# A change to a kernel

A Trainium2 kernel in raw Bass. Each change is traced through the code before it is run; then its result is given, and at the end why.

## The inputs

From the reference program:

~~~python
D_MODEL = 1024
BATCH = 1
SEQ = 256
DEPTH = 2
N_MIXERS = 2
N_ATTN_LAYERS = (DEPTH + 1) // 2
N_GDN_LAYERS = DEPTH // 2
D_FF = 2816
NORM_EPS = 1e-6
ATTN_Q_HEADS = 16
ATTN_KV_HEADS = 4
ATTN_HEAD_DIM = 64
ATTN_GROUP = ATTN_Q_HEADS // ATTN_KV_HEADS
WINDOW = 128
ATTN_BLOCK = 128
ROPE_DIM = ATTN_HEAD_DIM // 4
ROPE_THETA = 500000.0
ATTN_Q_W = ATTN_Q_HEADS * ATTN_HEAD_DIM
ATTN_KV_W = ATTN_KV_HEADS * ATTN_HEAD_DIM
ATTN_IN = ATTN_Q_W + 2 * ATTN_KV_W
GDN_HEADS = 8
GDN_DK = 128
GDN_DV = 128
GDN_CONV = 4
GDN_CHUNK = 64
GDN_QK_W = GDN_HEADS * GDN_DK
GDN_V_W = GDN_HEADS * GDN_DV
GDN_CONV_W = 2 * GDN_QK_W + GDN_V_W
GDN_IN = GDN_CONV_W + GDN_V_W + 2 * GDN_HEADS
kernel_name = "hybrid_swa_sink_gdn_macaron"
_drawn_inputs = setup_inputs
def setup_inputs(seed: int = 0) -> dict:
    key = jax.random.key(seed)
    ks = jax.random.split(key, 24)
    f32 = jnp.float32
    def nrm(k, shape, fan_in):
        return jax.random.normal(k, shape, f32) * (fan_in ** -0.5)
    def gain(k, shape):
        return 1.0 + 0.05 * jax.random.normal(k, shape, f32)
    x = jax.random.normal(ks[0], (BATCH, SEQ, D_MODEL), f32)
    positions = (jnp.arange(SEQ, dtype=jnp.int32)[None, :]
                 + jax.random.randint(ks[1], (BATCH, 1), 0, 4096, dtype=jnp.int32))
    dt = jnp.exp(jax.random.uniform(ks[17], (N_GDN_LAYERS, GDN_HEADS), f32, np.log(1e-3), np.log(1e-1)))
    return {
        "x": x,
        "positions": positions,
        "ffn1_norm": gain(ks[2], (DEPTH, D_MODEL)),
        "ffn1_w_gate_up": nrm(ks[3], (DEPTH, D_MODEL, 2 * D_FF), D_MODEL),
        "ffn1_w_down": nrm(ks[4], (DEPTH, D_FF, D_MODEL), D_FF),
        "mix_norm": gain(ks[5], (DEPTH, D_MODEL)),
        "ffn2_norm": gain(ks[6], (DEPTH, D_MODEL)),
        "ffn2_w_gate_up": nrm(ks[7], (DEPTH, D_MODEL, 2 * D_FF), D_MODEL),
        "ffn2_w_down": nrm(ks[8], (DEPTH, D_FF, D_MODEL), D_FF),
        "attn_w_in": nrm(ks[9], (N_ATTN_LAYERS, D_MODEL, ATTN_IN), D_MODEL),
        "attn_b_in": 0.02 * jax.random.normal(ks[10], (N_ATTN_LAYERS, ATTN_IN), f32),
        "attn_sinks": jax.random.normal(ks[11], (N_ATTN_LAYERS, ATTN_Q_HEADS), f32),
        "attn_w_out": nrm(ks[12], (N_ATTN_LAYERS, ATTN_Q_W, D_MODEL), ATTN_Q_W),
        "attn_b_out": 0.02 * jax.random.normal(ks[13], (N_ATTN_LAYERS, D_MODEL), f32),
        "gdn_w_in": nrm(ks[14], (N_GDN_LAYERS, D_MODEL, GDN_IN), D_MODEL),
        "gdn_conv_w": nrm(ks[15], (N_GDN_LAYERS, GDN_CONV, GDN_CONV_W), GDN_CONV),
        "gdn_A_log": jnp.log(jax.random.uniform(ks[16], (N_GDN_LAYERS, GDN_HEADS), f32, 1.0, 16.0)),
        "gdn_dt_bias": dt + jnp.log(-jnp.expm1(-dt)),
        "gdn_norm_w": gain(ks[18], (N_GDN_LAYERS, GDN_DV)),
        "gdn_w_out": nrm(ks[19], (N_GDN_LAYERS, GDN_V_W, D_MODEL), GDN_V_W),
        "final_norm": gain(ks[20], (D_MODEL,)),
    }
def setup_inputs(seed=0):
    import zlib
    import numpy as np
    out = dict(_drawn_inputs(seed))
    spreads = {}
    factors = {'gdn_norm_w': 2.681}
    for name, (base, spread) in spreads.items():
        noise = np.random.default_rng([zlib.crc32(name.encode()), seed]).standard_normal(out[name].shape)
        drawn = base * np.exp(spread * noise) if base else spread * noise
        out[name] = __import__('jax').numpy.asarray(drawn.astype(out[name].dtype))
    for name, factor in factors.items():
        out[name] = (out[name] * factor).astype(out[name].dtype)
    return out
~~~

## The kernel

This version passes the check below. Parts that the changes do not touch are left out, as marked.

~~~python
from contextlib import ExitStack
import numpy as np
import concourse.bass as bass
from concourse import mybir
ALU = mybir.AluOpType
ACT = mybir.ActivationFunctionType
F32 = mybir.dt.float32
F32R = mybir.dt.float32r
BF16 = mybir.dt.bfloat16
I32 = mybir.dt.int32
AX = mybir.AxisListType.X
P = 128
D = 1024
SEQ = 256
TT = SEQ // P
KT = D // P
DFF = 2816
FC = 256
NCH = DFF // FC
# ... lines 20 to 24 left out
HQ, HKV, DH = 16, 4, 64
# ... lines 26 to 29 left out
GH, DK = 8, 128
HG = 4
NG = GH // HG
CONV = 4
LEVELS = [2, 4, 8, 16, 32, 64]
GU_UNITS = 2 * NCH
DOWN_UNITS = DFF // (2 * P)
FFN_UNITS = GU_UNITS + DOWN_UNITS
ATT_IN_UNITS, OUT_UNITS = 6, D // (2 * P)
GDN_IN_UNITS = 4 * NG * 2
U_FFN = [0] * 4
# ... lines 41 to 45 left out
U_GDN = U_FFN[2] + FFN_UNITS
# ... lines 47 to 77 left out
FILL_NO = [FIRST_FILLS + n + (2 if items[-1] + 2 > Q_STEP else 0) for n, items in enumerate(FILLS)]
OUTS = [(c, t) for c in range(2) for t in range(TT)]
OUT_LAST = [max(i for i, (t1, p) in enumerate(ITEMS) if t1 == t and p // HALF_PAIRS == c) for c, t in OUTS]
OUT_PV = [ITEM_FILL[i] + 1 for i in OUT_LAST]
# ... lines 82 to 92 stand in the diff
PI_BELOW = 3.1415925
INV_FREQ = THETA ** (-np.arange(0, 2 * ROT, 2, dtype=np.float32) / (2 * ROT))
def build(nc, x, positions, ffn1_norm, ffn1_w_gate_up, ffn1_w_down, mix_norm, ffn2_norm,
# ... lines 96 to 98 left out
    with ctx:
        def sb(name, shape, dt=F32, where=ctx):
            return where.enter_context(nc.sbuf_tensor(name, shape, dt))
        def sem(name):
            return ctx.enter_context(nc.semaphore(name))
# ... lines 104 to 110 left out
        y_sb = sb("y_sb", [P, TT, D])
        ident = sb("ident", [P, P])
# ... lines 113 to 159 left out
        with ExitStack() as gdn_mem:
            g_oT_hi = sb("g_oT_hi", [P, KT, SEQ], F32R, gdn_mem)
            g_oT_lo = sb("g_oT_lo", [P, KT, SEQ], F32R, gdn_mem)
            cT = [sb(f"{n}_T", [P, HG, SEQ], F32, gdn_mem) for n in "qkv"]
            v_beta = sb("v_beta", [P, TT, HG, DK], F32, gdn_mem)
            k_dec = sb("k_dec", [P, HG, DK], F32, gdn_mem)
            k_w = sb("k_w", [P, HG, DK], F32, gdn_mem)
            ident_g = sb("ident_g", [P, P], BF16, gdn_mem)
            future = sb("future", [P, P], BF16, gdn_mem)
# ... lines 169 to 175 stand in the diff
            sc = sb("sc", [P, 14, TT, HG], F32, gdn_mem)
            head_vec = sb("head_vec", [P, 3, GH], F32, gdn_mem)
            sb("to_grid_2", [P, 88], F32, gdn_mem)
            with ExitStack() as early:
                wba_hi = sb("wba_hi", [P, KT, P], F32R, early)
                wba_lo = sb("wba_lo", [P, KT, P], F32R, early)
                ba_T = sb("ba_T", [P, SEQ], F32, early)
# ... lines 183 to 192 stand in the diff
        ACC = [(6, 7), (0, 1)]
        GATE_UP = [(6, 7), (0, 1), (2, 3)]
# ... lines 195 to 197 left out
        part_loaded = [[sem(f"part_loaded{u}_{j}") for j in range(4)] for u in range(FIRST)]
# ... lines 199 to 205 left out
        x_loaded = [[sem(f"x_loaded{t}_{half}") for half in range(2)] for t in range(TT)]
# ... lines 207 to 227 left out
        hT_lo_ready = sem("hT_lo_ready")
# ... lines 229 to 254 left out
        ba_psum = sem("ba_psum")
        ba_ready = sem("ba_ready")
# ... lines 257 to 262 left out
        z_silu = sem("z_silu")
        z_ready = sem("z_ready")
        g_fill = sem("g_fill")
        g_evac_act = sem("g_evac_act")
# ... lines 267 to 273 left out
        X_odd = sem("X_odd")
# ... lines 275 to 279 left out
        A_ready = sem("A_ready")
        Aqk_ready = sem("Aqk_ready")
# ... lines 282 to 292 stand in the diff
        W_ready = sem("W_ready")
        S_psum = sem("S_psum")
# ... lines 295 to 303 left out
        y_ready = [[sem(f"y_ready{t}_{half}") for half in range(2)] for t in range(TT)]
        out_stored = sem("out_stored")
        def rounds(eng, f, body):
            if f == 0:
                body(0)
            with eng.Fori(1 if f == 0 else 0, (NCH - 1) // 2) as i:
                body(i)
        def wait_split(eng, u0, i=0):
            eng.wait_ge(split_ready, u0 + 1 + 4 * i)
# ... lines 313 to 319 stand in the diff
        def raw_wait(u0, i):
            return 32 * (u0 // RING + (0 if u0 % RING < FIRST else 1)) + 32 * i
        @block.sync
        def _(sp):
# ... lines 324 to 389 left out
            for t in range(TT):
                for half in range(2):
                    at = slice(half * BANK, (half + 1) * BANK)
                    if (t, half) != (1, 0):
                        sp.wait_ge(y_ready[t][half], 1)
                        sp.dma_start(out[0, t * P:(t + 1) * P, at], y_sb[:, t, at]).then_inc(out_stored, 16)
            sp.wait_ge(out_stored, 16 * 2 * TT)
        @block.gpsimd
        def _(pool):
            steps = [0]
            def after(ins):
                steps[0] += 1
                ins.then_inc(pool_step, 1)
                pool.wait_ge(pool_step, steps[0])
            after(pool.memset(ident[:], 0.0))
            pool.affine_select(ident[:], ident[:], pattern=[[-1, P]], compare_op=ALU.not_equal, fill=1.0,
                               base=0, channel_multiplier=1).then_inc(ident_ready, 1)
# ... lines 407 to 415 left out
            pool.affine_select(score_mask[:, 1, :], score_mask[:, 1, :], pattern=[[-1, P]],
                               compare_op=ALU.is_ge, fill=MASKED, base=0,
                               channel_multiplier=1).then_inc(a_mask, 1)
# ... lines 419 to 446 left out
            pool.wait_ge(unit_done, U_GDN)
# ... lines 448 to 452 left out
            after(pool.memset(upper[:], 1.0))
            pool.affine_select(future[:], future[:], pattern=[[-1, P]], compare_op=ALU.is_ge, fill=-MASKED,
                               base=0, channel_multiplier=1)
            pool.affine_select(upper[:], upper[:], pattern=[[1, P]], compare_op=ALU.is_ge, fill=0.0,
                               base=0, channel_multiplier=-1)
            after(pool.memset(level1[:], 0.0))
            for b in LEVELS:
                pool.memset(level[b][:], 1.0)
# ... lines 461 to 485 stand in the diff
                                       norm_w[:].unsqueeze(1).broadcast_to([P, HG, DK]),
                                       ALU.mult).then_inc(z_ready, 1)
            pool.wait_ge(rstd_ready, RSTD_FINAL + 1)
            pool.wait_ge(xw_ready, 2)
            pool.tensor_scalar(y_sb[:, 0, BANK:D], y_sb[:, 0, BANK:D], rstd[:, 0:1], None,
                               ALU.mult).then_inc(y_ready[0][1], 1)
        @block.scalar
        def _(act):
            def split_hi(u0, i=0):
                act.wait_ge(raw_loaded[u0 % RING], raw_wait(u0, i))
                if u0 >= RING:
                    act.wait_ge(unit_done, u0 - RING + 1 + 4 * i)
                act.activation(w_hi[u0 % RING][:], w_raw[u0 % RING][:], ACT.Copy).then_inc(hi_ready, 1)
            def parts_hi(u0):
                for j in range(4):
                    act.wait_ge(part_loaded[u0][j], 16)
                    at = slice(j * BANK, (j + 1) * BANK)
                    act.activation(w_hi[u0][:, at], w_raw[u0][:, at], ACT.Copy).then_inc(
# ... lines 504 to 509 left out
            def enter_hi(e, ns=range(4)):
                for n in ns:
                    t, half = quarters(e)[n]
                    act.wait_ge(xT_psum, 4 * e + n + 1)
                    for j in range(4):
                        kt = 4 * half + j
                        z = act.activation(xT_hi[:, kt, t * P:(t + 1) * P],
                                           bank[ENTER_BANKS[t] + half][:, j * P:(j + 1) * P], ACT.Copy,
                                           scale=norm_cols[:, norm_col(e, kt):norm_col(e, kt) + 1])
                    z.then_inc(xT_hi_ready, 1)
            def hT_hi_part(f, j, i):
                act.wait_ge(hT_psum, NCH * f + j + 1 + 2 * i)
                act.activation(hT_hi[:, bass.ds((j + 2 * i) * BANK, BANK)], bank[4 + j % 2][:],
                               ACT.Copy).then_inc(hT_hi_ready, 1)
            def gate_chunk(f, j, i, before):
                u, c = U_FFN[f] + 2 * j, NCH * f + j
                act.wait_ge(unit_done, u + 2 + 4 * i)
                for t in range(TT):
                    if c >= 2 or looped(i):
                        act.wait_ge(h_ready, 2 * (c - 2) + t + 1 + 4 * i)
                    act.activation(silu_g[j % 2][:, t, :], bank[gu_banks(j)[t]][:, 0:FC], ACT.Silu,
# ... lines 531 to 537 stand in the diff
                if f == 0:
                    enter_hi(e, range(1, 3))
                    parts_hi(1)
# ... lines 541 to 547 left out
                if f == 3:
                    act.wait_ge(unit_done, U_FFN[3])
                    act.dma_start(final_w[:], final_norm.rearrange("(o n) -> o n", o=1).broadcast_to([P, D])
                                  ).then_inc(final_loaded, 16)
                root(RSTD_FFN[f])
                act.wait_ge(rstd_ready, RSTD_FFN[f])
                gate_chunk(f, 0, 0, False)
                if f == 0:
# ... lines 556 to 562 stand in the diff
                    if u + GU_UNITS + d + RING < U_END:
                        split_hi(u + GU_UNITS + d + RING)
                    if d == 0:
                        hT_hi_part(f, NCH - 1, 0)
            for n, w in enumerate([ffn1_norm, mix_norm, ffn2_norm]):
# ... lines 568 to 572 left out
            act.activation(norm_cols[:], bank[7][:, 0:NORM_ROWS], ACT.Copy).then_inc(cols_ready, 1)
            act.wait_ge(cols_ready, 1)
            act.wait_ge(xT_psum, 1)
            for j in range(4):
                act.activation(xT_hi[:, j, 0:P], bank[FIRST_BANKS[j]][:, 0:P], ACT.Copy,
                               scale=norm_cols[:, norm_col(0, j):norm_col(0, j) + 1]).then_inc(
# ... lines 579 to 581 left out
                act.activation(w_hi[0][:, at], w_raw[0][:, at], ACT.Copy).then_inc(first_hi if j < 3 else hi_ready, 1)
# ... lines 583 to 585 left out
            act.dma_start(b_in[:], attn_b_in[0:1, :].broadcast_to([P, 3 * BANK])).then_inc(a_loaded, 16)
            act.dma_start(b_out[:], attn_b_out[0:1, :].broadcast_to([P, D])).then_inc(a_loaded, 16)
            act.dma_start(sink[:], attn_sinks[0:1, :].broadcast_to([P, HQ])).then_inc(a_loaded, 16)
# ... lines 589 to 597 left out
            def att_evac(f, dst, src):
                act.wait_ge(a_fill, f + 1)
                act.activation(dst, src, ACT.Copy).then_inc(a_evac, 1)
# ... lines 601 to 612 left out
            for s in range(STEPS + 1):
                if s < len(ITEMS):
# ... lines 615 to 620 left out
                    for h in range(2):
                        act.activation(pr[:, h, 0:keys], bank[6 + s % 2][:, h * keys:(h + 1) * keys], ACT.Exp,
                                       scale=DH ** -0.5, bias=sm_nmax[:, s, h:h + 1], accum_out=sm_sum[:, s, h:h + 1])
# ... lines 624 to 633 left out
                for n, (c, t) in enumerate(OUTS):
                    if s == OUT_STEP[n]:
                        act.wait_ge(pv_done, OUT_PV[n])
                        act.activation(a_oT_hi[:, 4 * c:4 * c + 4, t * P:(t + 1) * P],
                                       bank[2 * c + t][:].rearrange("p (k n) -> p k n", k=4),
                                       ACT.Copy).then_inc(o_hi_ready, 1)
# ... lines 640 to 651 left out
            act.wait_ge(unit_done, U_GDN)
            act.dma_start(wba[:], gdn_w_in[0].rearrange("(t p) n -> p t n", p=P)[:, :, 4 * D:4 * D + 2 * GH]
                          ).then_inc(g_loaded, 16)
            act.dma_start(head_vec[:, 0, :], gdn_A_log[0:1, :].broadcast_to([P, GH])).then_inc(g_loaded, 16)
            act.dma_start(head_vec[:, 1, :], gdn_dt_bias[0:1, :].broadcast_to([P, GH])).then_inc(g_loaded, 16)
            act.dma_start(norm_w[:], gdn_norm_w[0:1, :].broadcast_to([P, DK])).then_inc(g_loaded, 16)
# ... lines 658 to 660 left out
            act.activation(wba_hi[:, :, 0:2 * GH], wba[:], ACT.Copy).then_inc(wba_hi_ready, 1)
            def conv(g, part, meanwhile=None):
                n = 4 * g + part
                act.wait_ge(unit_done, U_GDN + 2 * n + 2)
# ... lines 665 to 679 left out
            def squares(g, f, row, signal):
                t = f % 2
                act.wait_ge(g_fill, FILLS_G * g + f + 1)
# ... lines 683 to 686 left out
            def g_copy(g, f, dst):
                act.wait_ge(g_fill, FILLS_G * g + f + 1)
                act.activation(dst, bank[4 + f % 2][:].rearrange("p (h n) -> p h n", h=HG),
                               ACT.Copy).then_inc(g_evac_act, 1)
            def copy(ready, value, dst, b, signal):
                act.wait_ge(ready, value)
                act.activation(dst, bank[b][:].rearrange("p (h n) -> p h n", h=HG), ACT.Copy).then_inc(signal, 1)
            for g in range(NG):
                def b_and_a():
                    act.wait_ge(ba_psum, 1)
                    act.activation(ba_T[:], bank[6][:, 0:SEQ], ACT.Copy).then_inc(ba_ready, 1)
                def k_scaled():
                    act.wait_ge(k_scales, g + 1)
                    for h in range(HG):
                        z = act.activation(k_dec[:, h, :], bank[4][:, h * DK:(h + 1) * DK], ACT.Copy,
                                           scale=gates[:, 4, 0, HG * g + h:HG * g + h + 1])
                    z.then_inc(g_evac_k, 1)
                    for h in range(HG):
                        z = act.activation(k_w[:, h, :], bank[5][:, h * DK:(h + 1) * DK], ACT.Copy,
# ... lines 706 to 712 stand in the diff
                    act.activation(gates[:, 7], gates[:, 0], ACT.Exp, scale=-1.0).then_inc(gate_act, 1)
                    act.activation(gates[:, 8], gates[:, 6], ACT.Exp).then_inc(gate_act, 1)
# ... lines 715 to 721 left out
                for t in range(TT):
                    squares(g, t, 0, g_evac_act)
                for t in range(TT):
                    act.wait_ge(decay_diff, TT * g + t + 1)
                    act.activation(Lm[t][:], Lm[t][:], ACT.Exp, scale=-1.0).then_inc(decay_exp, 1)
                act.activation(spare[:], norm_cols[:, 0:1], ACT.Sqrt)
                for t in range(TT):
                    squares(g, FILL_K + t, 1, kq_ssq)
# ... lines 730 to 737 stand in the diff
                        act.wait_ge(O_final, TT * g)
                    act.activation(y_sb[:, t, 0:HG * DK].rearrange("p (h n) -> p h n", h=HG), bank[t][:].rearrange("p (h n) -> p h n", h=HG),
# ... lines 740 to 755 stand in the diff
                act.activation(spare[:], norm_cols[:, 0:1], ACT.Sqrt)
                copy(U_psum, TT * g + 2, Y[1][:], U_BANK[1], U_ready)
                for t in range(TT):
                    act.wait_ge(O_ready, TT * g + t + 1)
                    for h in range(HG):
                        z = act.activation(AT[t][:, h, :], Lm[t][:, h, :], ACT.Square, accum_out=sc[:, 8, t, h:h + 1])
                    z.then_inc(O_ssq, 1)
                act.wait_ge(o_inv, g + 1)
                act.activation(sc[:, 7], sc[:, 11], ACT.Sqrt).then_inc(o_root, 1)
                split_hi(U_GDN + 8 * g + 10)
                for t in range(TT):
                    act.wait_ge(g_fill, FILLS_G * g + FILL_O + t + 1)
                    act.activation(g_oT_hi[:, HG * g:HG * (g + 1), t * P:(t + 1) * P],
                                   bank[4 + t][:].rearrange("p (h n) -> p h n", h=HG),
                                   ACT.Copy).then_inc(o_hi_ready, 1)
# ... lines 771 to 779 left out
            def final_scale(t, half):
# ... lines 781 to 783 left out
                act.activation(y_sb[:, t, at], y_sb[:, t, at], ACT.Copy,
                               scale=rstd[:, t:t + 1]).then_inc(y_ready[t][half], 1)
# ... lines 786 to 794 left out
            act.dma_start(out[0, P:2 * P, 0:BANK], y_sb[:, 1, 0:BANK]).then_inc(out_stored, 16)
        @block.vector
        def _(dve):
            steps = [0]
            def after(ins):
                steps[0] += 1
                ins.then_inc(vec_step, 1)
                dve.wait_ge(vec_step, steps[0])
            def split_lo(u0, i=0):
                dve.wait_ge(hi_ready, u0 + 1 + 4 * i)
                dve.tensor_tensor(w_lo[u0 % RING][:], w_raw[u0 % RING][:], w_hi[u0 % RING][:].bitcast(F32),
                                  ALU.subtract).then_inc(split_ready, 1)
            def parts_lo(u0):
                for j in range(4):
# ... lines 809 to 813 left out
                    dve.tensor_tensor(w_lo[u0][:, at], w_raw[u0][:, at], w_hi[u0][:, at].bitcast(F32),
                                      ALU.subtract).then_inc(part_split if j < 3 else split_ready, 1)
# ... lines 816 to 838 left out
            def hT_lo_part(f, j, i):
                dve.wait_ge(hT_hi_ready, NCH * f + j + 1 + 2 * i)
                at = bass.ds((j + 2 * i) * BANK, BANK)
                dve.tensor_tensor(hT_lo[:, at], bank[4 + j % 2][:], hT_hi[:, at].bitcast(F32),
                                  ALU.subtract).then_inc(hT_lo_ready, 1)
            def gate_chunk(f, j, i, before):
                u, c = U_FFN[f] + 2 * j, NCH * f + j
                for t in range(TT):
                    dve.wait_ge(silu_ready, 2 * c + t + 1 + 4 * i)
                    if t == 0 and (c >= 2 or looped(i)):
                        dve.wait_ge(hT_psum, c - 1 + 2 * i)
                    dve.scalar_tensor_tensor(h_row[j % 2][:, t, :], bank[gu_banks(j)[t]][:, FC:2 * FC],
                                             rstd[:, t:t + 1], silu_g[j % 2][:, t, :],
# ... lines 852 to 858 stand in the diff
                    for t in range(TT):
                        for half in range(2):
# ... lines 861 to 863 left out
                        dve.tensor_scalar(diag_rstd[:, t, :], ident[:], rstd[:, t:t + 1], None,
# ... lines 865 to 885 left out
            def ffn(f, factor):
                u = U_FFN[f]
                enter(E_FFN[f], factor)
                split_lo(u + RING - 1)
# ... lines 890 to 896 stand in the diff
                    if u + GU_UNITS + d + RING < U_END:
                        split_lo(u + GU_UNITS + d + RING)
                    if d == 0:
                        hT_lo_part(f, NCH - 1, 0)
            dve.wait_ge(cols_ready, 1)
            for j in range(4):
# ... lines 903 to 915 left out
                dve.tensor_tensor(w_lo[0][:, at], w_raw[0][:, at], w_hi[0][:, at].bitcast(F32),
                                  ALU.subtract).then_inc(first_split if j < 3 else split_ready, 1)
# ... lines 918 to 958 left out
            for s in range(STEPS + 1):
# ... lines 960 to 984 left out
                for n, (c, t) in enumerate(OUTS):
                    if s == OUT_STEP[n]:
                        dve.wait_ge(o_hi_ready, n + 1)
                        dst = slice(t * P, (t + 1) * P)
                        dve.tensor_tensor(a_oT_lo[:, 4 * c:4 * c + 4, dst],
                                          bank[2 * c + t][:].rearrange("p (k n) -> p k n", k=4),
                                          a_oT_hi[:, 4 * c:4 * c + 4, dst].bitcast(F32),
                                          ALU.subtract).then_inc(o_lo_ready, 1)
# ... lines 993 to 1003 left out
            dve.tensor_tensor(wba_lo[:, :, 0:2 * GH], wba[:], wba_hi[:, :, 0:2 * GH].bitcast(F32),
                              ALU.subtract).then_inc(wba_ready, 1)
            def conv(g, part, split=True):
                n = 4 * g + part
                for shift in range(1, CONV):
                    for h in range(HG):
# ... lines 1010 to 1018 left out
                        elif h == HG - 1:
                            after(z)
                if part < 2 and split:
                    split_lo(U_GDN + 2 * n + 4)
                    if n:
                        split_lo(U_GDN + 2 * n + 5)
            def gate(ins):
# ... lines 1026 to 1035 stand in the diff
                conv(g, 0)
                if g == 0:
                    dve.wait_ge(dec_psum, 1)
                    dve.wait_ge(g_loaded, 16 * G_LOADS)
                    ba = bank[7][:, 0:TT * P].rearrange("p (t c) -> p t c", t=TT)
                    gate(dve.tensor_tensor(gates[:, 5], ba[:, :, GH:2 * GH],
                                           head_vec[:, 1, :].unsqueeze(1).broadcast_to([P, TT, GH]), ALU.add))
# ... lines 1043 to 1068 left out
                dve.wait_ge(g_evac_act, EVACS_G * g + 2)
# ... lines 1070 to 1072 left out
                dve.reciprocal(sc[:, 2:4], sc[:, 2:4]).then_inc(kq_inv, 1)
# ... lines 1074 to 1078 left out
                for t in range(TT):
                    dve.wait_ge(decay_exp, TT * g + t + 1)
                    dve.wait_ge(KK_psum, TT * g + t + 1)
                    for h in range(HG):
                        z = dve.scalar_tensor_tensor(Y[t][:, h, :], bank[KK_BANK[t]][:, h * P:(h + 1) * P],
                                                     sc[:, 5, t, h:h + 1], Lm[t][:, h, :], ALU.mult, ALU.mult)
                    z.then_inc(A_ready, 1)
# ... lines 1086 to 1094 stand in the diff
                split_lo(U_GDN + 8 * g + 8)
                for t in range(TT):
                    dve.wait_ge(QK_psum, TT * g + t + 1)
                    dve.tensor_tensor(Lm[t][:].rearrange("p h n -> p (h n)"), bank[QK_BANK[t]][:],
                                      Lm[t][:].rearrange("p h n -> p (h n)"), ALU.mult).then_inc(Aqk_ready, 1)
                nl = len(LEVELS)
# ... lines 1101 to 1119 stand in the diff
                dve.wait_ge(QS_psum, g + 1)
                for h in range(HG):
                    z = dve.tensor_scalar(Lm[1][:, h, :], bank[QS_BANK][:, h * P:(h + 1) * P],
# ... lines 1123 to 1126 left out
                dve.tensor_tensor(Lm[1][:].rearrange("p h n -> p (h n)"),
# ... lines 1128 to 1133 left out
                dve.reciprocal(sc[:, 11], sc[:, 10]).then_inc(o_inv, 1)
# ... lines 1135 to 1144 left out
                for t in range(TT):
                    dve.wait_ge(o_hi_ready, 4 + TT * g + t + 1)
                    dst = slice(t * P, (t + 1) * P)
                    dve.tensor_tensor(g_oT_lo[:, HG * g:HG * (g + 1), dst],
                                      bank[4 + t][:].rearrange("p (h n) -> p h n", h=HG),
                                      g_oT_hi[:, HG * g:HG * (g + 1), dst].bitcast(F32),
                                      ALU.subtract).then_inc(o_lo_ready, 1)
# ... lines 1152 to 1157 left out
            def final_weight(t, half):
                at = slice(half * BANK, (half + 1) * BANK)
                dve.tensor_tensor(y_sb[:, t, at], x_sb[:, t, at], final_w[:, at], ALU.mult).then_inc(xw_ready, 1)
# ... lines 1161 to 1185 left out
        def _(pe):
# ... lines 1187 to 1238 left out
            def gate_chunk(f, j, i):
                u, c = U_FFN[f] + 2 * j, NCH * f + j
                if j and (c >= 2 or looped(i)):
                    pe.wait_ge(h_ready, 2 * (c - 1) + 4 * i)
                for kh in range(2):
                    in_unit(u + kh, i, kh, gu_banks(j), E_FFN[f] if j == 0 else None)
# ... lines 1245 to 1277 left out
            def ffn(f, e_next):
                gate_chunk(f, 0, 0)
                if f == 0:
                    pe.wait_ge(conv_loaded, 16)
                    pe.transpose(bank[5][:, 0:CONV_ROWS], conv_rows,
# ... lines 1283 to 1296 stand in the diff
                    pe.transpose(bank[5][:, 0:P], ident[:], ident[:])
            pe.wait_ge(ident_ready, 1)
            warm(14)
            pe.wait_ge(rows_loaded, 16 * 3)
            pe.transpose(bank[7][:, 0:NORM_ROWS], norm_rows, ident[0:NORM_ROWS, 0:NORM_ROWS]).then_inc(cols_psum, 1)
# ... lines 1302 to 1405 left out
            def g_transposes(g, f, source):
                t = f % 2
                if f < 2:
                    if g:
# ... lines 1410 to 1420 stand in the diff
                wait_split(pe, u0)
                if e is not None:
# ... lines 1423 to 1431 left out
                z.then_inc(unit_done, 1)
            def heads(b, a, m, ready=None):
# ... lines 1434 to 1444 stand in the diff
                    g_transposes(g, FILL_O + t, lambda t, h: Lm[t][:, h, :])
            q_T, k_T, v_T = cT
            nl = len(LEVELS)
            for g in range(NG):
                u = U_GDN + 8 * g
# ... lines 1450 to 1492 left out
                for t in range(TT):
                    g_transposes(g, FILL_K + t, lambda t, h: k_T[:, h, tile[t]])
                for t in range(TT):
                    heads(KK_BANK[t], lambda h: k_T[:, h, tile[t]],
# ... lines 1497 to 1499 left out
                for t in range(TT):
                    pe.wait_ge(A_ready, TT * g + t + 1)
# ... lines 1502 to 1543 stand in the diff
                heads(O_BANK[0], lambda h: AqkT[0][:, h, :], lambda h: Y[0][:, h, :]).then_inc(O_psum, 1)
                pe.wait_ge(W_ready, g + 1)
                pe.wait_ge(S_ready, g + 1)
                for h in range(HG):
                    o = bank[U_BANK[1]][:, h * P:(h + 1) * P]
                    pe.matmul(o, XT[1][:, h, :], v_beta[:, 1, h, :], start=True, stop=False)
                    z = pe.matmul(o, X[1][:, h, :], X[0][:, h, :], start=False, stop=True)
                z.then_inc(U_psum, 1)
                heads(QS_BANK, lambda h: q_T[:, h, tile[1]], lambda h: X[0][:, h, :]).then_inc(QS_psum, 1)
                pe.wait_ge(U_ready, TT * g + 2)
                heads(O_BANK[1], lambda h: AqkT[1][:, h, :], lambda h: Y[1][:, h, :]).then_inc(O_psum, 1)
# ... lines 1555 to 1568 left out
_OUT = (1, SEQ, D)
def kernel(**inputs):
# ... lines 1571 to 1574 left out
    for name in _INS:
        a = np.ascontiguousarray(inputs[name])
        arrays[f"in_{name}"] = a
        args.append(nc.dram_tensor(f"in_{name}", a.shape, mybir.dt.from_np(a.dtype), kind="ExternalInput").ap())
    args.append(nc.dram_tensor("out_0", _OUT, F32, kind="ExternalOutput").ap())
# ... lines 1580 to 1582 left out
~~~

## The check

Each version is built for the chip and then run in the instruction-level simulator with its race detector on. The run must end, and the outputs must be finite and agree with the reference within bounds. A version can fail by a data race, a semaphore race, a deadlock, NaN or inf, wrong values, a read of memory that it has not written, or a refusal by the build. The simulator fills memory that was never written with NaN and refuses most reads of bytes that still belong to an earlier tile.

## Change 1, to the kernel above

~~~diff
--- before.py
+++ after.py
@@ -82,11 +82,11 @@
 OUT_STEP = [i + 4 for i in OUT_LAST]
 CONV_BANKS = [(0, 1), (2, 3), (6, 7)]
 R_BANK, KK_BANK, QK_BANK = [0, 1], [2, 3], [6, 7]
-Y_BANK, Z_BANK, ZT_BANK = [2, 3], [6, 0], [7, 1]
+Y_BANK, Z_BANK, XT_BANK = [2, 3], [6, 0], [7, 1]
 U_BANK, O_BANK, W_BANK, S_BANK, QS_BANK = [2, 6], [7, 3], 3, 6, 2
 RHO, RK = 12, 13
-FILL_Q, FILL_K, FILL_A, FILL_X, FILL_AQK, FILL_V, FILL_O, FILLS_G = range(0, 16, 2)
-EVACS_G = 10
+FILL_Q, FILL_K, FILL_A, FILL_XO, FILL_AQK, FILL_V, FILL_X, FILL_O, FILLS_G = range(0, 18, 2)
+EVACS_G = 12
 TWO_PI = 2 * np.pi
 TURN = [6.28125, 0.001935302734375, TWO_PI - 6.28125 - 0.001935302734375]
 ROUND = 12582912.0
@@ -169,7 +169,7 @@
             upper = sb("upper", [P, P], F32, gdn_mem)
             ones = sb("ones", [P, P], F32, gdn_mem)
             level1 = sb("level1", [P, P], F32, gdn_mem)
-            level = {b: sb(f"level{b}", [P, HG * P // 2], F32, gdn_mem) for b in LEVELS}
+            level = {b: sb(f"level{b}", [P, P], F32, gdn_mem) for b in LEVELS}
             AqkT = [sb(f"AqkT{t}", [P, HG, P], F32, gdn_mem) for t in range(TT)]
             norm_w = sb("norm_w", [P, DK], F32, gdn_mem)
             gates = sb("gates", [P, 10, TT, GH], F32, gdn_mem)
@@ -183,10 +183,12 @@
                 wba = sb("wba", [P, KT, 2 * GH], F32, early)
             with ExitStack() as late:
                 Lm = [sb(f"Lm{t}", [P, HG, P], F32, late) for t in range(TT)]
-                AT = [sb(f"AT{t}", [P, HG, P], F32, late) for t in range(TT)]
                 Y = [sb(f"Y{t}", [P, HG, P], F32, late) for t in range(TT)]
                 X = [sb(f"X{t}", [P, HG, P], F32, late) for t in range(TT)]
                 XT = [sb(f"XT{t}", [P, HG, P], F32, late) for t in range(TT)]
+                A_odd = [[sb(f"A_odd{t}_{b}", [P, HG * P // 2], F32, late) for b in LEVELS] for t in range(TT)]
+            AT = [y_sb[:, t, D // 2:D].rearrange("p (h n) -> p h n", h=HG) for t in range(TT)]
+            X_of = [[X[t], Lm[t]] for t in range(TT)]
         bank = [ctx.enter_context(nc.psum_tensor(f"bank{i}", [P, BANK], F32)) for i in range(8)]
         ENTER_BANKS = [4, 2]
         FIRST_BANKS = [4, 0, 1, 3]
@@ -282,11 +284,11 @@
         X_ready = sem("X_ready")
         XT_psum = sem("XT_psum")
         XT_copied = sem("XT_copied")
-        XT_ready = sem("XT_ready")
+        X_kept = sem("X_kept")
+        A_packed = sem("A_packed")
         Y_psum = sem("Y_psum")
         Y_ready = sem("Y_ready")
         Z_psum = sem("Z_psum")
-        ZT_psum = sem("ZT_psum")
         U_psum = sem("U_psum")
         U_ready = sem("U_ready")
         W_psum = sem("W_psum")
@@ -313,7 +315,21 @@
         def block_columns(ap, b, odd):
             return ap.rearrange("p (n h b) -> p n h b", h=2, b=b)[:, :, odd, :]
         def even_odd(ap, odd):
-            return ap.rearrange("p h (n b) -> p h n b", b=2)[:, :, :, odd]
+            return ap.rearrange("p h (n o b) -> p h n o b", o=2, b=2)[:, :, :, :, odd]
+        def flat(heads):
+            return heads[:].rearrange("p h n -> p (h n)")
+        def first_halves(t, odd):
+            return flat(X[t]).rearrange("p (o h n b) -> p h n o b", o=2, h=HG, b=2)[:, :, :, :, odd]
+        def half_of(x, odd):
+            return flat(x)[:, odd * HG * P // 2:(odd + 1) * HG * P // 2]
+        def by_next(ap, b):
+            if b == LEVELS[-1]:
+                return ap.rearrange("p (n b) -> p n b", b=b)
+            return ap.rearrange("p (n o b) -> p n o b", o=2, b=b)
+        def next_halves(x, b, odd):
+            if b == LEVELS[-1]:
+                return block_columns(flat(x), b, odd)
+            return flat(x).rearrange("p (o n h b) -> p n o h b", o=2, h=2, b=b)[:, :, :, odd, :]
         def looped(i):
             return not isinstance(i, int)
         block = ctx.enter_context(nc.Block())
@@ -461,25 +477,42 @@
             after(pool.memset(block_columns(level1[:], 1, 0), -1.0))
             views = [(1, block_columns(level1[:], 1, 0)[:, :, 0], lambda sign: [[2 * sign, P // 2]])]
             for b in LEVELS:
-                views.append((b, level[b][:].rearrange("p (g n b) -> p g n b", g=HG, b=b),
-                              lambda sign, b=b: [[0, HG], [2 * b * sign, P // (2 * b)], [0, b]]))
-            for b, v, pattern in views:
+                views.append((0, level[b][:].rearrange("p (n b) -> p n b", b=b),
+                              lambda sign, b=b: [[b * sign, P // b], [0, b]]))
+            for first, v, pattern in views:
                 z = pool.affine_select(v, v, pattern=pattern(-1), compare_op=ALU.is_ge,
-                                       fill=0.0, base=-b, channel_multiplier=1)
+                                       fill=0.0, base=-first, channel_multiplier=1)
             after(z)
-            for b, v, pattern in views:
+            for (first, v, pattern), last in zip(views, [1] + [b - 1 for b in LEVELS]):
                 z = pool.affine_select(v, v, pattern=pattern(1), compare_op=ALU.is_ge,
-                                       fill=0.0, base=2 * b - 1, channel_multiplier=-1)
+                                       fill=0.0, base=last, channel_multiplier=-1)
             z.then_inc(g_masks, 1)
             pool.wait_ge(g_loaded, 16 * G_LOADS)
+            nl = len(LEVELS)
             for g in range(NG):
                 if g:
                     pool.wait_ge(O_psum, TT * g)
                 else:
                     pool.wait_ge(ba_psum, 1)
                 for t in range(TT):
-                    pool.tensor_copy(even_odd(X[t][:], 1), even_odd(ident[:].unsqueeze(1).broadcast_to([P, HG, P]), 1)
+                    pool.tensor_copy(first_halves(t, 1), even_odd(ident[:].unsqueeze(1).broadcast_to([P, HG, P]), 1)
                                      ).then_inc(X_odd, 1)
+                for n, b in enumerate(LEVELS):
+                    for t in range(TT):
+                        pool.wait_ge(g_evac_act, EVACS_G * g + 2 + t + 1)
+                        pool.tensor_copy(A_odd[t][n][:].rearrange("p (n b) -> p n b", b=b),
+                                         block_columns(AT[t].rearrange("p h n -> p (h n)"), b, 1)).then_inc(A_packed, 1)
+                for n, b in enumerate(LEVELS):
+                    x, y = n % 2, (n + 1) % 2
+                    for t in range(TT):
+                        pool.wait_ge(X_ready, TT * ((nl + 1) * g + n) + t + 1)
+                        if n == 0:
+                            pool.wait_ge(X_odd, TT * g + t + 1)
+                            pool.wait_ge(g_fill, FILLS_G * g + FILL_AQK + t + 1)
+                        else:
+                            pool.wait_ge(X_kept, TT * (nl * g + n - 1) + t + 1)
+                        pool.tensor_copy(next_halves(X_of[t][y], b, 1),
+                                         by_next(half_of(X_of[t][x], 1), b)).then_inc(X_kept, 1)
                 for t in range(TT):
                     pool.wait_ge(z_silu, TT * g + t + 1)
                     pool.tensor_tensor(y_sb[:, t, 0:HG * DK].rearrange("p (h n) -> p h n", h=HG), y_sb[:, t, 0:HG * DK].rearrange("p (h n) -> p h n", h=HG),
@@ -531,7 +564,8 @@
                                    scale=rstd[:, t:t + 1]).then_inc(silu_ready, 1)
                 split_hi(u + 4, i)
                 if before:
-                    hT_hi_part(f, j - 1, i)
+                    hT_hi_part(f, 0, i)
+                    hT_hi_part(f, 1, i)
                 split_hi(u + 5, i)
             def ffn(f):
                 e, u = E_FFN[f], U_FFN[f]
@@ -556,7 +590,7 @@
                     act.wait_ge(cols_psum, 2)
                     act.activation(conv_cols[:], bank[5][:, 0:CONV_ROWS], ACT.Copy).then_inc(conv_cols_ready, 1)
                 def two_chunks(i):
-                    gate_chunk(f, 1, i, True)
+                    gate_chunk(f, 1, i, False)
                     gate_chunk(f, 2, i, True)
                 rounds(act, f, two_chunks)
                 for d in range(DOWN_UNITS - 1):
@@ -706,7 +740,7 @@
                                            scale=sc[:, 6, 1, h:h + 1])
                     z.then_inc(g_evac_k, 1)
                     for t in range(TT):
-                        g_copy(g, FILL_A + t, AT[t][:])
+                        g_copy(g, FILL_A + t, AT[t])
                 conv(g, 0, b_and_a if g == 0 else None)
                 if g == 0:
                     act.wait_ge(gate_dve, 3)
@@ -730,8 +764,11 @@
                 act.wait_ge(kq_inv, g + 1)
                 act.activation(sc[:, RHO:RK + 1], sc[:, 2:4], ACT.Sqrt).then_inc(kq_root, 1)
                 conv(g, 2, k_scaled)
-                for t in range(TT):
-                    g_copy(g, FILL_X + t, XT[t][:])
+                split_hi(U_GDN + 8 * g + 9)
+                for t in range(TT):
+                    act.wait_ge(g_fill, FILLS_G * g + FILL_XO + t + 1)
+                    act.activation(XT[t][:, 0:2, :], bank[4 + t][:, 0:2 * P].rearrange("p (h n) -> p h n", h=2),
+                                   ACT.Copy).then_inc(g_evac_act, 1)
                 act.wait_ge(unit_done, U_GDN + 8 * (g + 1))
                 for t in range(TT):
                     if g:
@@ -740,16 +777,21 @@
                                    ACT.Silu).then_inc(z_silu, 1)
                 for t in range(TT):
                     g_copy(g, FILL_AQK + t, AqkT[t][:])
-                for t in range(TT):
-                    act.wait_ge(g_fill, FILLS_G * g + FILL_V + t + 1)
-                    for h in range(HG):
-                        z = act.activation(v_beta[:, t, h, :], bank[4 + t][:, h * DK:(h + 1) * DK], ACT.Copy,
-                                           scale=sc[:, 4, t, h:h + 1])
-                    z.then_inc(g_evac_act, 1)
-                split_hi(U_GDN + 8 * g + 9)
-                for n in range(1, len(LEVELS)):
+                nl = len(LEVELS)
+                for n in range(1, nl):
                     for t in range(TT):
-                        copy(XT_psum, TT * ((len(LEVELS) - 1) * g + n - 1) + t + 1, XT[t][:], ZT_BANK[t], XT_copied)
+                        act.wait_ge(XT_psum, TT * ((nl - 1) * g + n - 1) + t + 1)
+                        act.activation(XT[t][:, 0:2, :], bank[XT_BANK[t]][:, 0:2 * P].rearrange("p (h n) -> p h n", h=2),
+                                       ACT.Copy).then_inc(XT_copied, 1)
+                    if n <= TT:
+                        t = n - 1
+                        act.wait_ge(g_fill, FILLS_G * g + FILL_V + t + 1)
+                        for h in range(HG):
+                            z = act.activation(v_beta[:, t, h, :], bank[4 + t][:, h * DK:(h + 1) * DK], ACT.Copy,
+                                               scale=sc[:, 4, t, h:h + 1])
+                        z.then_inc(g_evac_act, 1)
+                for t in range(TT):
+                    g_copy(g, FILL_X + t, XT[t][:])
                 copy(U_psum, TT * g + 1, Y[0][:], U_BANK[0], U_ready)
                 copy(W_psum, g + 1, X[1][:], W_BANK, W_ready)
                 copy(S_psum, g + 1, X[0][:], S_BANK, S_ready)
@@ -852,7 +894,8 @@
                                              ALU.mult, ALU.mult).then_inc(h_ready, 1)
                 split_lo(u + 4, i)
                 if before:
-                    hT_lo_part(f, j - 1, i)
+                    hT_lo_part(f, 0, i)
+                    hT_lo_part(f, 1, i)
                 split_lo(u + 5, i)
             def enter(e, factor, scaled=False):
                 if scaled:
@@ -890,7 +933,7 @@
                 dve.wait_ge(rstd_ready, RSTD_FFN[f])
                 gate_chunk(f, 0, 0, False)
                 def two_chunks(i):
-                    gate_chunk(f, 1, i, True)
+                    gate_chunk(f, 1, i, False)
                     gate_chunk(f, 2, i, True)
                 rounds(dve, f, two_chunks)
                 for d in range(DOWN_UNITS - 2):
@@ -1026,10 +1069,6 @@
                 gsteps[0] += 1
                 ins.then_inc(gate_dve, 1)
                 return gsteps[0]
-            def flat(heads):
-                return heads[:].rearrange("p h n -> p (h n)")
-            def narrow(b, size):
-                return bank[b][:, 0:HG * P // 2].rearrange("p (m b) -> p m b", b=size)
             gsteps = [0]
             for g in range(NG):
                 hs = slice(HG * g, HG * (g + 1))
@@ -1086,9 +1125,9 @@
                 for t in range(TT):
                     dve.wait_ge(A_ready, TT * g + t + 1)
                     dve.wait_ge(X_odd, TT * g + t + 1)
-                    after(dve.tensor_tensor(even_odd(X[t][:], 0), even_odd(Y[t][:], 0),
+                    after(dve.tensor_tensor(first_halves(t, 0), even_odd(Y[t][:], 0),
                                             even_odd(level1[:].unsqueeze(1).broadcast_to([P, HG, P]), 0), ALU.mult))
-                    dve.tensor_tensor(even_odd(X[t][:], 0), even_odd(X[t][:], 0),
+                    dve.tensor_tensor(first_halves(t, 0), first_halves(t, 0),
                                       even_odd(ident[:].unsqueeze(1).broadcast_to([P, HG, P]), 0),
                                       ALU.add).then_inc(X_ready, 1)
                 conv(g, 2)
@@ -1101,19 +1140,15 @@
                 for n, b in enumerate(LEVELS):
                     for t in range(TT):
                         dve.wait_ge(Y_psum, TT * (nl * g + n) + t + 1)
-                        dve.tensor_tensor(block_columns(flat(Y[t]), b, 0), narrow(Y_BANK[t], b),
-                                          level[b][:].rearrange("p (m b) -> p m b", b=b),
+                        dve.tensor_tensor(Y[t][:, 0:2, :],
+                                          bank[Y_BANK[t]][:, 0:2 * P].rearrange("p (h n) -> p h n", h=2),
+                                          level[b][:].unsqueeze(1).broadcast_to([P, 2, P]),
                                           ALU.mult).then_inc(Y_ready, 1)
+                    x, y = n % 2, (n + 1) % 2
                     for t in range(TT):
-                        if n < nl - 1:
-                            dve.wait_ge(Z_psum, TT * ((nl - 1) * g + n) + t + 1)
-                            dve.tensor_tensor(block_columns(flat(X[t]), b, 0), block_columns(flat(X[t]), b, 0),
-                                              narrow(Z_BANK[t], b), ALU.subtract).then_inc(X_ready, 1)
-                        else:
-                            dve.wait_ge(ZT_psum, TT * g + t + 1)
-                            dve.tensor_tensor(
-                                block_columns(flat(XT[t]), b, 1)[0:b], block_columns(flat(XT[t]), b, 1)[0:b],
-                                narrow(ZT_BANK[t], b)[0:b], ALU.subtract).then_inc(XT_ready, 1)
+                        dve.wait_ge(Z_psum, TT * (nl * g + n) + t + 1)
+                        dve.tensor_tensor(next_halves(X_of[t][y], b, 0), by_next(half_of(X_of[t][x], 0), b),
+                                          by_next(bank[Z_BANK[t]][:, 0:2 * P], b), ALU.subtract).then_inc(X_ready, 1)
                 split_lo(U_GDN + 8 * g + 9)
                 dve.wait_ge(O_psum, TT * g + 1)
                 dve.tensor_copy(Lm[0][:].rearrange("p h n -> p (h n)"), bank[O_BANK[0]][:]).then_inc(O_ready, 1)
@@ -1283,14 +1318,15 @@
                                  ident[0:CONV_ROWS, 0:CONV_ROWS]).then_inc(cols_psum, 1)
                 def two_chunks(i):
                     gate_chunk(f, 1, i)
+                    gate_chunk(f, 2, i)
                     h_transposes(f, 0, i)
-                    gate_chunk(f, 2, i)
                     h_transposes(f, 1, i)
                 rounds(pe, f, two_chunks)
                 for d in range(DOWN_UNITS):
                     out_unit(U_FFN[f] + GU_UNITS, d, DOWN_UNITS, hT,
                              lambda kt, t: pe.wait_ge(hT_lo_ready, NCH * f + kt // 2 + 1), e_next)
                     if d == 1:
+                        pe.wait_ge(hT_lo_ready, NCH * f + NCH - 2)
                         h_transposes(f, NCH - 1, 0)
             def warm(count):
                 for n in range(count):
@@ -1410,11 +1446,11 @@
                         pe.wait_ge(o_lo_ready, 4 + TT * (g - 1) + t + 1)
                 elif f < FILL_A:
                     pe.wait_ge(g_evac_act, EVACS_G * g + t + 1)
-                elif f < FILL_X:
+                elif f < FILL_XO:
                     pe.wait_ge(g_evac_k, TT * g + t + 1)
                 else:
-                    pe.wait_ge(g_evac_act, EVACS_G * g + 2 + (f - FILL_X) + 1)
-                for h in range(HG):
+                    pe.wait_ge(g_evac_act, EVACS_G * g + 2 + (f - FILL_XO) + 1)
+                for h in range(2 if f // TT == FILL_XO // TT else HG):
                     z = pe.transpose(bank[4 + t][:, h * P:(h + 1) * P], source(t, h), ident[:])
                 z.then_inc(g_fill, 1)
             def channel_unit(u0, kh, banks, e=None):
@@ -1434,11 +1470,12 @@
                 for h in range(HG):
                     z = pe.matmul(bank[b][:, h * P:(h + 1) * P], a(h), m(h), start=True, stop=True)
                 return z
-            def half_heads(to, a, m, b, odd):
-                for h in range(HG):
-                    z = pe.matmul(bank[to][:, h * P // 2:(h + 1) * P // 2].rearrange("p (n b) -> p n b", b=b),
-                                  a[:, h, :], block_columns(m[:, h, :], b, odd), start=True, stop=True)
+            def pairs(to, a, m):
+                for p in range(HG // 2):
+                    z = pe.matmul(bank[to][:, p * P:(p + 1) * P], a(p), m(p), start=True, stop=True)
                 return z
+            def pair(ap, p):
+                return ap[:, p * P:(p + 1) * P]
             def o_transposes(g):
                 for t in range(TT):
                     pe.wait_ge(O_final, TT * g + t + 1)
@@ -1502,42 +1539,47 @@
                     g_transposes(g, FILL_A + t, lambda t, h: Y[t][:, h, :])
                 in_unit(u + 7, 0, 1, (0, 1))
                 for t in range(TT):
-                    pe.wait_ge(X_ready, 2 * nl * g + t + 1)
-                    g_transposes(g, FILL_X + t, lambda t, h: X[t][:, h, :])
+                    pe.wait_ge(X_ready, TT * (nl + 1) * g + t + 1)
+                    pe.wait_ge(X_odd, TT * g + t + 1)
+                    g_transposes(g, FILL_XO + t, lambda t, p: pair(half_of(X[t], 1), p))
                 pe.wait_ge(conv_sum, HG * (3 * g + 3))
                 for t in range(TT):
                     heads(QK_BANK[t], lambda h: q_T[:, h, tile[t]],
                           lambda h: k_T[:, h, tile[t]]).then_inc(QK_psum, 1)
                 for n, b in enumerate(LEVELS):
                     for t in range(TT):
-                        pe.wait_ge(X_ready, 2 * nl * g + 2 * n + t + 1)
-                        half_heads(Y_BANK[t], AT[t], X[t], b, 0).then_inc(Y_psum, 1)
+                        x = X_of[t][n % 2]
+                        pe.wait_ge(X_ready, TT * ((nl + 1) * g + n) + t + 1)
+                        pe.wait_ge(A_packed, TT * (nl * g + n) + t + 1)
                         if n:
-                            for h in range(HG):
-                                z = pe.transpose(bank[ZT_BANK[t]][:, h * P:(h + 1) * P], X[t][:, h, :], ident[:])
+                            pe.wait_ge(X_kept, TT * (nl * g + n - 1) + t + 1)
+                        pairs(Y_BANK[t], lambda p: pair(A_odd[t][n], p), lambda p: pair(half_of(x, 0), p)).then_inc(Y_psum, 1)
+                        if n:
+                            for p in range(HG // 2):
+                                z = pe.transpose(bank[XT_BANK[t]][:, p * P:(p + 1) * P], pair(half_of(x, 1), p), ident[:])
                             z.then_inc(XT_psum, 1)
                     if n == 0:
                         for t in range(TT):
                             pe.wait_ge(Aqk_ready, TT * g + t + 1)
                             g_transposes(g, FILL_AQK + t, lambda t, h: Lm[t][:, h, :])
+                        pe.wait_ge(z_silu, TT * (g + 1))
+                    elif n <= TT:
                         pe.wait_ge(conv_ready, 3 * g + 3)
-                        for t in range(TT):
-                            g_transposes(g, FILL_V + t, lambda t, h: v_T[:, h, tile[t]])
-                        pe.wait_ge(z_silu, TT * (g + 1))
+                        g_transposes(g, FILL_V + n - 1, lambda t, h: v_T[:, h, tile[t]])
                     for t in range(TT):
                         if n == 0:
                             pe.wait_ge(g_evac_act, EVACS_G * g + 4 + t + 1)
                         else:
                             pe.wait_ge(XT_copied, TT * ((nl - 1) * g + n - 1) + t + 1)
-                        pe.wait_ge(Y_ready, 2 * nl * g + 2 * n + t + 1)
-                        if n < nl - 1:
-                            half_heads(Z_BANK[t], XT[t], Y[t], b, 0).then_inc(Z_psum, 1)
-                        else:
-                            half_heads(ZT_BANK[t], Y[t], XT[t], b, 1).then_inc(ZT_psum, 1)
-                pe.wait_ge(XT_ready, TT * g + 1)
+                        pe.wait_ge(Y_ready, TT * (nl * g + n) + t + 1)
+                        pairs(Z_BANK[t], lambda p: XT[t][:, p, :], lambda p: Y[t][:, p, :]).then_inc(Z_psum, 1)
+                for t in range(TT):
+                    pe.wait_ge(X_ready, TT * ((nl + 1) * g + nl) + t + 1)
+                    pe.wait_ge(X_kept, TT * (nl * g + nl - 1) + t + 1)
+                    g_transposes(g, FILL_X + t, lambda t, h: X[t][:, h, :])
+                pe.wait_ge(g_evac_act, EVACS_G * (g + 1) - 1)
+                heads(U_BANK[0], lambda h: XT[0][:, h, :], lambda h: v_beta[:, 0, h, :]).then_inc(U_psum, 1)
                 pe.wait_ge(g_evac_act, EVACS_G * (g + 1))
-                heads(U_BANK[0], lambda h: XT[0][:, h, :], lambda h: v_beta[:, 0, h, :]).then_inc(U_psum, 1)
-                pe.wait_ge(XT_ready, TT * (g + 1))
                 heads(W_BANK, lambda h: k_w[:, h, :], lambda h: XT[1][:, h, :]).then_inc(W_psum, 1)
                 pe.wait_ge(U_ready, TT * g + 1)
                 heads(S_BANK, lambda h: k_dec[:, h, :], lambda h: Y[0][:, h, :]).then_inc(S_psum, 1)
~~~

### Trace

1. Inventory, in diff order.
- Constants: ZT_BANK becomes XT_BANK, FILL_XO is new and FILL_X moves, EVACS_G goes 10 to 12.
- `level[b]` shrinks to [P, P].
- `late`: AT leaves and becomes a view of `y_sb[:, t, 512:1024]`. A_odd (12 tiles of 256 floats) is added at the end, and `X_of` ping-pongs X and Lm.
- Semaphores: X_kept and A_packed are added, XT_ready and ZT_psum removed. New view helpers appear.
- Pool: new masks, new X_odd view, A packing, and the X_kept copies.
- Act, DVE and PE FFN: hT part 0 moves after chunk 2, where part 1 already was. PE adds an hT_lo_ready wait.
- Act: XO evacuation, XT halves, v_beta spread over n, FILL_X copy at the end.
- DVE: X_ready on every level, masked Y, new X into the other buffer.
- PE: pair matmuls, new transposes, new waits.

2. FFN order. The PE now runs chunk 1, chunk 2, transposes 0 and 1. Does the DVE block? For f=0, c=2, i=0 it waits for `hT_psum` >= 1. Of `h_ready`, the PE's chunk 2 waits only for >= 2 (chunk 0), then transposes chunk 0, so the wait is met. At i=1, chunk 1 waits for `h_ready` >= 4, given by chunk 1 of the previous trip.

3. Can transposes of chunk 2 overwrite bank 4 before hT_lo part 0 has read it? The PE's second chunk at i=1 uses units 8 and 9. `split_lo(u + 5, i)` for unit 9 sits after both `hT_lo_part` calls on the DVE, and the PE waits for that split, so a path exists. A middle trip has the same shape. After the last trip (i=4), chunk 10 goes to bank 4. The added wait is 11f+9, which covers chunks 0 to 8, chunk 8 being the last user of bank 4. The `h_transposes` body is left out.

4. Evacuation counts for g=0: squares 1-2, A 3-4, XO 5-6, AQK 7-8, V 9-10, X 11-12. EVACS_G=12 agrees. FILL_X t=0 has f=12 and waits for 2+6+1=9, which is V0 leaving bank 4. The U matmul waits for 11, which is XT[0], and W waits for 12. These match.

5. Levels. X_ready adds 2 for the initial X and 2 for each of six levels, 14 = TT*(nl+1) per group. X_kept gives 12 and A_packed 12, matching nl=6. At n=0 Pool writes Lm through `X_of[t][1]`. It waits for `g_fill` of FILL_AQK, whose transposes read Lm, and DVE's write for n=0 waits for Z_psum, which follows those transposes on the PE. At n=1 the target is X. Pool's overwrite of the odd half waits for X_ready of level 0, reached through Z_psum, which follows the XO transposes and the Y matmuls reading X. After six levels the result is back in X, which FILL_X reads.

6. AT in y_sb. The z data uses columns 0:512, AT uses 512:1024. Pool's packing waits for `EVACS_G * g + 2 + t + 1`, the A copies. Act's Square scratch comes after U and O, hence after A_packed. Final weights are written by the DVE after O_ssq. No overlap remains among the printed lines.

7. Operands. `first_halves` yields partition, h, n, o with counts 128, 4, 32, 2. `next_halves` yields partition and three free dims. Pool touches only SBUF. DVE's subtraction has one PSUM input. Nothing here is illegal.

8. Space. `late` was 10 tiles of 2048 B = 20480 B. It is now 8 of them plus 12 of 1024 B = 28672 B. The levels fall from 6144 to 3072 B. Growth is 5120 B, and the total cannot be formed from the printed lines.

9. Placement. `early` and `late` are successive scopes that start at the same address. In `early`: wba_hi [P, 8, 128] fp32 at 0-4096, wba_lo at 4096-8192, ba_T [P, 256] at 8192-9216, wba [P, 8, 16] at 9216-9728. Old `late`: Lm 0-4096, AT 4096-8192, Y 8192-12288, X 12288-16384. X then lay wholly beyond the early tiles. New `late`: Lm 0-4096, Y 4096-8192, X[0] 8192-10240, X[1] 10240-12288. So X[0] now covers all of ba_T and wba.

10. Who first writes X[0], and behind what? Pool at g=0: `pool.wait_ge(ba_psum, 1)`, then `pool.tensor_copy(first_halves(t, 1), ...)`. The view takes every odd element of all 512, so elements 1, 3, ..., 255 fall in ba_T. Its other waits in the GDN phase are `unit_done` >= `U_GDN`, `g_loaded` and its own mask work.

11. Who uses ba_T? Act's `b_and_a`: `act.wait_ge(ba_psum, 1)`, then `act.activation(ba_T[:], bank[6][:, 0:SEQ], ACT.Copy).then_inc(ba_ready, 1)`. The same increment releases both writers, and Pool never waits for `ba_ready` or `dec_psum`. Act's write of ba_T and Pool's write of X[0] therefore touch the same bytes with nothing between them. The later read of ba_T, behind `ba_ready`, is unordered with Pool as well; its PE lines are left out. In the old layout that same wait was harmless, because X started at 12288.

12. Does wba matter? It is read by the wba_hi copy and by wba_lo's subtraction, both ahead of the b/a matmuls behind `ba_psum`. That part of X[0] is ordered. Y now lies over wba_lo; Act's squares, which write Y first, wait for `g_fill`, which the PE raises after the b/a matmuls, and DVE writes Y well after `dec_psum`, so that is ordered too. Only ba_T is open.

13. Weighing. Levels, counts and FFN order hold. The overlap of ba_T and X[0] exists on every schedule, since no semaphore path joins Act's copy to Pool's copy. A race detector should report it before any value is compared. Wrong gates or a stale-tile read would be second outcomes of the same fault, and a refusal for space is possible but cannot be shown. The forecast is a data race in the first GDN group.

Verdict before the run: it fails with a data race (chance of passing: 10 in 100).

### Result

The version failed with a data race.

~~~text
RaceCondition: Single-core race (core 0)
WRITE(X0) without proper synchronization with prior op WRITE(ba_T) which is Activation instruction #413, but this WRITE is only synchronized with Activation instructions through #406.
Prior Instruction I-1608 : ACT Activation wait:S[ba_psum]>=1 out=[dt.float32@ba_T_set:[[256, 128], [1, 256]]] in=[dt.float32@bank6_set:[[512, 128], [1, 256]], 0, 1, 0] func=ActivationFunctionType.Copy  update:S[ba_ready]++1
Current Instruction I-725 :  PL TensorCopy wait:S[ba_psum]>=1 out=[dt.float32@X0_set+1:[[512, 128], [2, 128], [256, 2]]] in=[dt.float32@ident_set+1:[[128, 128], [0, 4], [2, 64]]]  update:S[X_odd]++1
~~~

## Trying a fix

Steps 9 to 11 found it: Activation #413 writes `ba_T`, Pool's I-725 writes `X0`, both released by `ba_psum`; Pool is ordered only through #406. Pool must follow the PE's `ba_T` reads too, which `dec_psum` covers, as DVE's whole read of bank 7 shows; `ba_ready` would leave them open.

~~~diff
--- before.py
+++ after.py
@@ -494,5 +494,5 @@
                     pool.wait_ge(O_psum, TT * g)
                 else:
-                    pool.wait_ge(ba_psum, 1)
+                    pool.wait_ge(dec_psum, 1)
                 for t in range(TT):
                     pool.tensor_copy(first_halves(t, 1), even_odd(ident[:].unsqueeze(1).broadcast_to([P, HG, P]), 1)
~~~

The PE's first `dec_psum` likely follows its last read of `ba_T`, and so Act's write behind `ba_ready`; both then precede Pool's copy. That chain needs nothing from `X_odd`, so no cycle should arise, and later increments come in PE order. `wba` is ordered already. The remaining risk lies in what the early race hid: the packed levels, the `y_sb` reuse and left-out PE waits. Passing is the likelier outcome. Chance of passing: 84 in 100.

The patched version passed the check.

The pass confirms that the race is gone and that no second fault showed; the patched version was not run on a chip. The new wait cures the fault by ordering Pool behind the use of `ba_T`. "DVE's whole read of bank 7" goes through the view `bank[7][:, 0:TT * P]`, half the bank, and takes only some columns of it. That `dec_psum` follows the PE reads was inferred, their lines being left out. Pool could instead wait for `gate_dve` >= 1, since DVE's first increment of it follows its own wait for `dec_psum`; this was not run.

## Why change 1 failed

The deciding rule, that two writes to the same bytes need an ordering path, comes from the message. The architecture page of the Trainium skill says engines run independently except through semaphores, so a chip is exposed too: odd elements of X[0] or odd columns of `ba_T` can be lost, depending on timing (not run).

The trace in hindsight. The forecast was right, and for the real cause. Steps 9 to 11 decided it.

Step 7 has one false line: `next_halves` "yields partition and three free dims". At b=64 it returns `block_columns(flat(x), b, odd)`, which has two free dims; three holds for b=2 to 32.

The other numbers recount: X_ready 14 per group, EVACS_G 12, the 11f+9 wait, 28672 bytes for `late` and growth of 5120.

Step 3 leaned on the left-out `h_transposes` body, and step 12 on left-out PE lines for the b/a matmuls. The patched version keeps the FFN order, the counts and every tile's place, so its pass settles the doubts of steps 3 and 8 as far as the check goes. Of step 12 it supports the ordering of Y against `wba_lo`. X[0] against `wba` now rests on the later `dec_psum`, so the claim that `ba_psum` alone orders them stays untested.

To carry over. When a tile is added, removed, resized or reordered in a scope that reuses another scope's bytes, recompute the offsets of it and every later tile, and check that the first writes to each are ordered, directly or through other engines, after every access to the old tiles now underneath. A wait for an event that also releases such an access does not give that order.
